# A change to a kernel

A Trainium2 kernel in raw Bass. Each change is traced through the code before it is run; then its result is given, and at the end why.

## The inputs

From the reference program:

~~~python
D_MODEL = 1024
BATCH = 1
SEQ = 2048
DEPTH = 1
DEC_BATCH = 8
DEC_SEQ = 1
PAST_LEN = 2048
PAGE_SIZE = 128
HEAD_DIM_A = 64
N_HEADS_A = D_MODEL // 128
N_KV_A = N_HEADS_A // 4
GROUP_A = N_HEADS_A // N_KV_A
WIDTH_A = N_HEADS_A * HEAD_DIM_A
WINDOW = 128
BLOCK_Q = 128
ROT_DIM = HEAD_DIM_A // 4
ROPE_THETA = 500000.0
HEAD_DIM_B = 128
N_HEADS_B = D_MODEL // 256
WIDTH_B = N_HEADS_B * HEAD_DIM_B
CHUNK_B = 64
EPS = 1e-6
PROJ_SIZES = [WIDTH_A, N_KV_A * HEAD_DIM_A, N_KV_A * HEAD_DIM_A, WIDTH_A,
              WIDTH_B, WIDTH_B, WIDTH_B, WIDTH_B]
D_IN = sum(PROJ_SIZES)
SPLIT_POINTS = [int(s) for s in np.cumsum(PROJ_SIZES)[:-1]]
kernel_name = 'hybrid_swa_sink_hgrn2_gated_merge_adaln_step'
_drawn_inputs = setup_inputs
def setup_inputs(seed: int = 0) -> dict:
    key = jax.random.key(seed)
    ks = jax.random.split(key, 24)
    f32 = jnp.float32
    nrm = lambda k, shape, s: jax.random.normal(k, shape, f32) * s
    D = D_MODEL
    return {
        'x_prompt': nrm(ks[0], (BATCH, SEQ, D), 1.0),
        'x_sample': nrm(ks[1], (DEC_BATCH, DEC_SEQ, D), 1.0),
        'cache_win_k': nrm(ks[2], (DEPTH, DEC_BATCH, WINDOW, N_KV_A, HEAD_DIM_A), 1.0),
        'cache_win_v': nrm(ks[3], (DEPTH, DEC_BATCH, WINDOW, N_KV_A, HEAD_DIM_A), 1.0),
        'state_hgrn': nrm(ks[4], (DEPTH, DEC_BATCH, N_HEADS_B, HEAD_DIM_B, HEAD_DIM_B), 0.3),
        'c_prompt': nrm(ks[5], (BATCH, D), 1.0),
        'c_sample': nrm(ks[6], (DEC_BATCH, D), 1.0),
        'w_ada': nrm(ks[7], (DEPTH, D, 3 * D), 0.5 * D ** -0.5),
        'b_ada': nrm(ks[8], (DEPTH, 3 * D), 0.02),
        'norm_g': 1.0 + nrm(ks[9], (DEPTH, D), 0.05),
        'w_in': nrm(ks[10], (DEPTH, D, D_IN), D ** -0.5),
        'q_norm_g': 1.0 + nrm(ks[11], (DEPTH, HEAD_DIM_A), 0.05),
        'k_norm_g': 1.0 + nrm(ks[12], (DEPTH, HEAD_DIM_A), 0.05),
        'sinks': nrm(ks[13], (DEPTH, N_HEADS_A), 0.5),
        'lb_logits': nrm(ks[14], (DEPTH + 1, WIDTH_B), 0.5),
        'o_norm_g': 1.0 + nrm(ks[15], (DEPTH, HEAD_DIM_B), 0.05),
        'w_merge': nrm(ks[16], (DEPTH, D, 2 * D), D ** -0.5),
        'b_merge': nrm(ks[17], (DEPTH, 2 * D), 0.1),
        'w_proj_a': nrm(ks[18], (DEPTH, WIDTH_A, D), WIDTH_A ** -0.5),
        'w_proj_b': nrm(ks[19], (DEPTH, WIDTH_B, D), WIDTH_B ** -0.5),
        'w_out': nrm(ks[20], (DEPTH, D, D), D ** -0.5),
    }
def setup_inputs(seed=0):
    import zlib
    import numpy as np
    out = dict(_drawn_inputs(seed))
    spreads = {}
    factors = {'q_norm_g': 27.185, 'sinks': 200.0, 'o_norm_g': 5.297, 'b_merge': 6.126}
    for name, (base, spread) in spreads.items():
        noise = np.random.default_rng([zlib.crc32(name.encode()), seed]).standard_normal(out[name].shape)
        drawn = base * np.exp(spread * noise) if base else spread * noise
        out[name] = __import__('jax').numpy.asarray(drawn.astype(out[name].dtype))
    for name, factor in factors.items():
        out[name] = (out[name] * factor).astype(out[name].dtype)
    return out
~~~

## The kernel

This version passes the check below. Parts that the changes do not touch are left out, as marked.

~~~python
import numpy as np
import concourse.bass as bass
from concourse import mybir
from contextlib import ExitStack
F32, F32R, I32, U8 = mybir.dt.float32, mybir.dt.float32r, mybir.dt.int32, mybir.dt.uint8
ALU, ACT, AX = mybir.AluOpType, mybir.ActivationFunctionType, mybir.AxisListType
D, SEQ, NS = 1024, 2048, 8
TB, NIT = 512, 4
P, KT, NT = 128, D // 128, TB // 128
HB = 4
DH, G, M4 = 64, 2, 4
EPS = 1e-6
NEG = -1e30
C_QA, C_KA, C_VA, C_ZA, C_QB, C_FB, C_IB, C_ZB = 0, 512, 640, 768, 1280, 1792, 2304, 2816
V_ADA, V_NG, V_BM, V_LB0, V_LB1, V_OG, NV = 0, 24, 32, 48, 52, 56, 57
def _merges():
    out = [(c, j) for j in range(4) for c in ("ga", "gb")]
    for j in range(8):
        out += [("pa", j), ("pb", j)] + ([("ga", j + 2), ("gb", j + 2)] if 1 < j < 6 else [])
    return out
UNITS = ([("B", t) for t in range(NT)] + [("A", t) for t in range(NT)] + [("za", m) for m in range(4)]
         + [("f", h) for h in range(4)] + [("qb", h) for h in range(4)] + [("ib", t) for t in range(NT)] + [("zb", h) for h in range(4)]
         + _merges()
         + [(o, t) for o in ("o0", "o1", "o2") for t in range(NT)])
NU = len(UNITS)
UIX = {u: n for n, u in enumerate(UNITS)}
OUT_COLS = {"o0": (0, 3), "o1": (3, 3), "o2": (6, 2)}
BLOCKS = ([("q", 3), ("k", 0), ("v", 0)] + [("q", m) for m in range(3)] + [("za", m) for m in range(4)]
          + [("f", h) for h in range(4)] + [("qb", h) for h in range(4)] + [("ib", h) for h in range(4)]
          + [("zb", h) for h in range(4)] + [u for u in _merges() if u[0] != "pb"]
          + [("out", j) for j in range(8)])
NB = len(BLOCKS)
BIX = {u: n for n, u in enumerate(BLOCKS)}
NSLOT, NRAW = 6, 3
SLOT = [n % NSLOT for n in range(22)] + [4, 5, 0, 1]
SLOT[18:22] = [0, 1, 2, 3]
SLOT += [(3 + n) % NSLOT for n in range(24)] + [3, 4, 5, 0, 1, 2, 3, 4]
def unit_blocks(u):
    kind, j = UNITS[u]
    if kind == "A":
        return [BIX[("q", m)] for m in range(3)]
    if kind == "B":
        return [BIX[("q", 3)], BIX[("k", 0)], BIX[("v", 0)]]
    if kind == "ib":
        return [BIX[("ib", h)] for h in range(4)]
    if kind in OUT_COLS:
        c, n = OUT_COLS[kind]
        return [BIX[("out", c + i)] for i in range(n)]
    return [BIX[("pa" if kind == "pb" else kind, j)]]
FIRST_UNIT, FINAL_UNIT = {}, {}
for _u in range(NU):
    for _b in unit_blocks(_u):
        FIRST_UNIT.setdefault(_b, _u)
        FINAL_UNIT[_b] = _u
GROUPS = {0: [["q3", "k0", "v0"], ["q0", "q1", "q2"], ["za0", "za1", "za2", "za3"], ["f0", "f1", "f2", "f3"],
              ["qb0", "qb1", "qb2", "qb3"], ["ib0", "ib1", "ib2", "ib3"], ["zb0", "zb1", "zb2", "zb3"],
              ["ga0", "gb0", "ga1", "gb1"], ["ga2", "gb2", "ga3", "gb3"], ["ga4", "gb4", "ga5", "gb5"],
              ["ga6", "gb6", "ga7", "gb7"]],
          1: [["pa0", "pa1"], ["pa2", "pa3"], ["pa4", "pa5"], ["pa6", "pa7"],
              ["out0", "out1", "out2", "out3"], ["out4", "out5", "out6", "out7"]]}
GROUPS = {it: [[BIX[(n[:-1], int(n[-1]))] for n in g] for g in gs] for it, gs in GROUPS.items()}
EARLY = {BIX[n]: v for n, v in {("q", 3): .5, ("k", 0): .5, ("v", 0): 1, ("q", 0): 2, ("q", 1): 2.5,
                                ("q", 2): 3}.items()}
OUT_AT = (56.5, 57.5, 58, 59.5, 60.5, 61.5, 64.5, 65.5)
SPOT, HOLDER, ATTACH, BURST_AT = [], [], {}, {}
COST = {"A": 3, "B": 3, "pa": 2, "pb": 2, "o0": 3, "o1": 3, "o2": 2}
BEGIN = [0]
for _u in range(NIT * NU):
    BEGIN.append(BEGIN[-1] + COST.get(UNITS[_u % NU][0], 4))
IDEAL, _due = [0] * (NIT * NB), []
for _n in reversed(range(NIT * NB)):
    _t = BEGIN[NU * (_n // NB) + FIRST_UNIT[_n % NB]] - 7
    _due.append(min([_t] + [_t_ - 2.75 for _t_ in _due[-1:]]))
    IDEAL[_n] = max([_u for _u in range(NIT * NU) if BEGIN[_u + 1] <= _due[-1]] + [0])
_holder, _prev = {}, -1
for _n in range(NIT * NB):
    _it, _b = divmod(_n, NB)
    kind, j = BLOCKS[_b]
    _spot = max([SPOT[-1] if SPOT else -1, _n - NRAW if _n < 8 else -1, _holder.get(SLOT[_b], -1),
                 int(IDEAL[_n]) if _n >= 8 else -1])
    if _n - NRAW in BURST_AT and _n >= 8:
        _spot = max(_spot, int(BURST_AT[_n - NRAW] + .5))
    assert _spot < _it * NU + FIRST_UNIT[_b], (_n, _spot)
    SPOT.append(_spot)
    HOLDER.append(_holder.get(SLOT[_b], -1))
    ATTACH.setdefault(_spot, []).append(_n)
    _holder[SLOT[_b]] = _it * NU + FINAL_UNIT[_b]
    if (_n, _b) in [(_n, b) for g in GROUPS.get(_it, []) for b in g]:
        _prev = max(_prev + .5, _spot + 1, NU + 29.5 if _it else 0)
        if _n in EARLY:
            _prev = EARLY[_n]
        if kind == "out":
            _prev = NU + OUT_AT[j]
        BURST_AT[_n] = _prev
        assert kind in ("q", "k", "v", "out") or _prev < _it * NU + FIRST_UNIT[_b] + (1 if _n in EARLY else 0), (_n, _prev)
SIDE, USES, BANK, PARTS = {}, {b: [] for b in ("XA", "XB", "XC", "XD")}, {}, {}
def put(it, u, hf, task, a, bank=None, key=None):
    SIDE.setdefault((it, u, hf), []).append((task, a, bank, key or (it, task, a)))
for _t in range(NT):
    BANK[(-1, "xT", _t)] = "XB" if _t % 2 else "XA"
    USES[BANK[(-1, "xT", _t)]].append((-1, "xT", _t))
SAMPLE_SLOT = {}
S_AT = (18, 20, 23, 26, 28, 31, 33, 36, 38)
def at_half(it, n, *rest):
    put(it, n // 2, n % 2, *rest)
put(0, 0, 0, "xturn", 3)
for it in range(NIT):
# ... lines 108 to 120 left out
    for _t in range(NT):
# ... lines 122 to 126 left out
    for _n in range(9):
        if _n >= 1:
            at_half(it, S_AT[_n], "PT", _n - 1, "XB")
        if _n < 8:
            at_half(it, S_AT[_n], "S", _n, "XA")
        if _n >= 1:
            at_half(it, S_AT[_n] + 1, "PV", _n - 1, "XB")
        if _n < 8:
            at_half(it, S_AT[_n] + 1, "norm", _n)
    put(it, 20, 0, "dg", 0, "XA")
    for _l in range(7):
        at_half(it, 42 + 2 * _l, "level", _l, "XA" if _l % 2 else "XB")
    for _t in range(NT):
        put(it, 28 + _t, 0, "KT", _t, "XC")
        put(it, 28 + _t, 1, "o", _t, "XB")
        put(it, 28 + _t, 1, "st", _t, "XA")
    put(it, 32, 0, "onorm", 0)
    for _t in range(NT):
        at_half(it, 67 + _t, "yT", _t, "XB" if _t % 2 else "XA")
    if it < NIT - 1:
        for _n, _t in enumerate((2, 3, 0, 1)):
            put(it, (40, 41, 46, 47)[_n], 1, "xst", _t)
        put(it, 50, 1, "rstd", 0)
        for _t in range(NT):
            put(it, (55, 56, 63, 65)[_t], 1, "sx_", _t)
            put(it, (60, 61, 64, 66)[_t], 1, "xT", _t, "XB" if _t % 2 else "XA")
            put(it, (61, 63, 65, 67)[_t], 0, "hh", _t)
    if it == 0:
        for _n in range(11):
            _s = SAMPLE_SLOT[(0, _n)] + 1
            put(0, int(_s), int(2 * _s) % 2, "sy" if _n in (0, 1, 5) else "sx", _n, "XC")
        put(0, 33, 0, "sQ", 0, "XC")
        for _r in range(2):
            _u = (43, 52)[_r]
            put(0, _u, 0, "sT", _r, "XC"), put(0, _u + 1, 1, "sS", _r, "XC"), put(0, _u + 3, 0, "snorm", _r)
            put(0, _u + 4, 1, "sP", _r, "XC"), put(0, _u + 6, 0, "sO", _r, "XC")
    if it == 1:
        for _b in range(NS):
            at_half(1, _b + 1, "vB", _b, "XD")
            at_half(1, _b + 2, "so", _b, "XC", (1, "so", 0))
        put(1, 6, 0, "soss", 0, "XC")
        for _n in range(6):
            _s = SAMPLE_SLOT[(1, _n)] + 1
            put(1, int(_s), int(2 * _s) % 2, "sx", _n, "XC")
            if _n >= 4:
                _s += 1 + (_n == 4)
                put(1, int(_s), int(2 * _s) % 2, "sOT", _n - 4, "XC")
for it in range(NIT):
    for u in range(NU):
        for hf in (0, 1):
            for _task, _a, _bank, _key in SIDE.get((it, u, hf), []):
                if _bank:
                    if _key not in BANK:
                        BANK[_key] = _bank
                        USES[_bank].append(_key)
                    PARTS.setdefault(_key, []).append((_task, _a))
USE = {key: n for b in USES for n, key in enumerate(USES[b])}
TH = {(c, j): j for c in ("za", "f", "zb") for j in range(4)}
TH.update({(c, j): (4, 6, 0, 2, 0, 2, 0, 2)[j] + (c == "gb") for j in range(8) for c in ("ga", "gb")})
TH_PREV, _last = {}, {}
for _it in range(NIT):
    for _u in UNITS:
        if _u in TH:
# ... lines 190 to 192 left out
SEMS = (["D0_full", "D1_full", "D0_free", "D1_free"] + [f"X{c}_{w}" for c in "ABCD" for w in ("full", "free")]
# ... lines 194 to 201 left out
class Eng:
    def __init__(self, eng, own, sems):
        self.e, self.own, self.sems = eng, own, sems
        self.n, self.seen, self.at = {}, {}, None
    def wait_ge(self, name, n):
        if n > self.seen.get(name, 0):
            self.e.wait_ge(self.sems[name], n)
            self.seen[name] = n
    def done(self, ins, name=None, at=None, by=1):
        name = name or self.own
        self.n[name] = self.n.get(name, 0) + by
        ins.then_inc(self.sems[name], by)
        self.at = (name, at or self.n[name])
    def settle(self):
        self.wait_ge(*self.at)
    def unit_full(self, it, u):
        self.wait_ge(f"D{u % 2}_full", (it * NU + u) // 2 + 1)
    def unit_left(self, it, kind, j):
        u = UIX[(kind, j)]
        self.wait_ge(f"D{u % 2}_free", (it * NU + u) // 2 + 1)
    def leave(self, ins, it, u):
        self.done(ins, f"D{u % 2}_free", (it * NU + u) // 2 + 1)
    def full(self, *key):
        self.wait_ge(f"{BANK[key]}_full", USE[key] + 1)
    def freed(self, *key):
        self.wait_ge(f"{BANK[key]}_free", USE[key] + 1)
    def free(self, ins, *key):
        self.done(ins, f"{BANK[key]}_free", USE[key] + 1)
def build(nc, A, O):
    ctx = ExitStack()
    with ctx:
        def sb(name, shape, dt=F32):
            return ctx.enter_context(nc.sbuf_tensor(name, shape, dt))
# ... lines 235 to 250 left out
        state = sb("state", [P, HB, P])
        kT = sb("kT", [P, P + TB])
        vtok = sb("vtok", [P, NT + 1, P])
        kbuf = sb("kbuf", [P, NT, 2 * DH])
        h_hi, h_lo = sb("h_hi_t", [P, KT, TB], F32R), sb("h_lo_t", [P, KT, TB], F32R)
        w_raw = sb("w_raw", [P, NRAW, KT, P])
        w_hi, w_lo = sb("w_hi_t", [P, NSLOT, KT, P], F32R), sb("w_lo_t", [P, NSLOT, KT, P], F32R)
        R1 = sb("x_or_AT", [P, 2048])
        x_t = R1[:, :].rearrange("p (s n) -> p s n", s=2)
        AT = R1[:, :].rearrange("p (h n) -> p h n", h=HB)
        grow = R1[:, 0:D]
        first = ExitStack()
        R2 = first.enter_context(nc.sbuf_tensor("p_or_hf", [P, 1024], F32))
        first.close()
        esel_t = sb("esel_t", [P, 1024], F32R)
        p_t = R2[:, :].rearrange("p (m n) -> p m n", m=M4)
        R3 = sb("PT_or_qa", [P, 1024])
        PT = R3[:, :].rearrange("p (a n) -> p a n", a=2)
        hf = [r[:, :].rearrange("p (k n) -> p k n", k=KT) for r in (R2, R3)]
        th = sb("th_t", [P, 4, TB])
        yf = sb("yf_t", [P, 2, TB])
        sqt = th[:, 2:4]
        qa, q3 = (yf[:, :, c:c + w].rearrange("p s (n d) -> p s n d", d=DH) for c, w in ((0, 384), (384, 128)))
        acc = sb("acc_t", [P, TB])
        kst = sb("kst_t", [P, HB, P])
        hS, yS = sb("hS_or_yS", [P, KT, 32]), sb("cT_or_ab", [P, KT, 32])
        srow = sb("srow", [P, TB])
        first = ExitStack()
        rowsS = first.enter_context(nc.sbuf_tensor("rowsS", [8, 1280], F32))
        first.close()
        rowsR = sb("rows_r", [8, 1280], F32R)
        qkS, vS, ibS = rowsS[:, 0:640], rowsS[:, 640:768], rowsS[:, 768:1280]
# ... lines 283 to 285 left out
        AT32 = kst[:, :, :].rearrange("p h (t i) -> p (h t) i", t=NT)
        sq_in = ibS[:, 0:256]
        esel = esel_t[0:8, :].rearrange("p (b n) -> p b n", b=NS)
        ib_hi, ib_lo = rowsR[:, 0:512], rowsR[:, 768:1280]
        qz_b = R3[:, :].rearrange("p (h b c) -> p h b c", h=HB, b=NS)
        vrow, selbc = kst[0:NV, 0], kst[:, 1]
        first = ExitStack()
        s_st = first.enter_context(nc.sbuf_tensor("s_st", [P, NS, HB * P], F32))
        first.close()
        ya_hi, ya_lo = sb("ya_hi_t", [P, 4, TB], F32R), sb("ya_lo_t", [P, 4, TB], F32R)
        first = ExitStack()
        sza = first.enter_context(nc.sbuf_tensor("silu_za", [P, 4, TB], F32))
        ibtok = first.enter_context(nc.sbuf_tensor("ibtok", [P, NT, HB * P], F32))
        first.close()
        first = ExitStack()
        xr = first.enter_context(nc.sbuf_tensor("xr", [P, NT, D], F32))
        first.close()
        yb_hi, yb_lo = sb("yb_hi_t", [P, 4, TB], F32R), sb("yb_lo_t", [P, 4, TB], F32R)
        first = ExitStack()
        qq = first.enter_context(nc.sbuf_tensor("qq", [P, HB, TB], F32))
        ff = first.enter_context(nc.sbuf_tensor("ff", [P, HB, TB], F32))
        kk = first.enter_context(nc.sbuf_tensor("kk", [P, HB, TB], F32))
        qT = first.enter_context(nc.sbuf_tensor("qT_or_szb", [P, M4, TB], F32))
        first.close()
        szb = qT
        y_hi, y_lo = sb("y_hi_t", [P, KT, TB], F32R), sb("y_lo_t", [P, KT, TB], F32R)
        def thx(kind, j):
            n = TH[(kind, j)]
            return th[:, n, :] if n < 4 else (R2, R3)[n // 2 - 2][:, TB * (n % 2):TB * (n % 2) + TB]
        def f32(ap):
            return ap.bitcast(F32)
        sm = sb("sm", [P, 688])
        def small(n, start=[0]):
            a = sm[:, start[0]:start[0] + n]
            start[0] += n
            return a
# ... lines 322 to 330 left out
        def part(n, start=[0]):
            a = sS[:, start[0]:start[0] + n]
            start[0] += n
            return a
# ... lines 335 to 341 left out
        pb = {}
        for b, w in (("D0", 512), ("D1", 512), ("XA", 1024), ("XB", 1024), ("XC", 512), ("XD", 512)):
            pb[b] = ctx.enter_context(nc.psum_tensor(f"ps_{b}", [P, w], F32))
        XA, XB, XC, XD = (pb[b] for b in ("XA", "XB", "XC", "XD"))
        S = {n: ctx.enter_context(nc.semaphore("s_" + n)) for n in SEMS}
        def flat(t, n):
            return t.rearrange("p h n -> p (h n)")[:, 0:n]
        ada = [flat(t, 2 * D) for t in (qq[:, :, :], ff[:, :, :], kk[:, :, :], qT[:, :, :], sza[:, :, :],
                                        ibtok[:, :, :], s_st[:, 0:4], th[:, :, :])]
        gate_w = [ada[k].rearrange("p (k n) -> p k n", k=2) for k in (1, 2, 4, 5)]
        x_p = [x_t[:, 0], x_t[:, 1]] + [s_st[:, 4 + 2 * n:6 + 2 * n].rearrange("p a n -> p (a n)") for n in (0, 1)]
        mod_rows = ada[0]
        cT = yS
        xs_row = R3[0:8, :]
        bg = R1[:, D:2 * D]
        lm_in = acc[:, 0:80]
        w_in, w_merge = A["w_in"][0], A["w_merge"][0]
        w_pa, w_pb, w_out = A["w_proj_a"][0], A["w_proj_b"][0], A["w_out"][0]
        x, xs = A["x_prompt"][0], A["x_sample"][:, 0, :]
        def block_dmas(n):
            kind, j = BLOCKS[n % NB]
            dst = w_raw[:, n % NRAW]
            if kind in ("q", "za"):
                c = (C_QA if kind == "q" else C_ZA) + DH * j
                return [(dst[:, :, DH * g:DH * g + DH],
                         w_in[:, c + 256 * g:c + 256 * g + DH].rearrange("(k p) c -> p k c", p=P))
                        for g in range(G)]
            if kind == "pa":
                cs = slice(P * j, P * j + P)
                return [(dst[DH * g:DH * g + DH, 0:4, :],
# ... lines 372 to 383 left out
        for it in (0, 1):
# ... lines 385 to 390 left out
        def _(sp):
            s = Eng(sp, "none", S)
            def load(dst, src, name, **kw):
                s.done(sp.dma_start(dst, src, **kw), name, by=16)
# ... lines 395 to 398 left out
            def ada_load(k):
                load(ada[k], A["w_ada"][0, P * k:P * k + P, 0:2 * D], f"ada{k}")
# ... lines 401 to 413 left out
            def weights(n):
                if n >= NRAW:
                    s.wait_ge("w_lo", n - NRAW + 1)
                    if n - NRAW in bursts:
                        s.wait_ge(*bursts[n - NRAW])
                for dst, src in block_dmas(n):
                    load(dst, src, f"w_in{n % NRAW}")
            def x_tile(it, t):
                load(x_t[:, t % 2], x[(it + 1) * TB + P * t:(it + 1) * TB + P * t + P, :], f"x_in{t % 2}")
            later = {}
            for it in range(NIT):
                b0 = it * NU
                if it < NIT - 1:
                    later.setdefault(b0 + 33, []).append(("xst", it, 0))
                    later.setdefault(b0 + 43, []).append(("x01", it, 0))
                    later.setdefault(b0 + 60, []).append(("x23", it, 2))
                    later.setdefault(b0 + 61, []).append(("x23", it, 3))
                later.setdefault(b0 + 59, []).append(("xr", it, 0))
                for t in range(NT):
                    if it == NIT - 1:
                        later.setdefault(b0 + 64 + t, []).append(("out1", it, t))
                    later.setdefault(b0 + 68 + t, []).append(("out", it, t))
            later.setdefault(3, []).append(("win", 0, 0))
            later.setdefault(40, []).append(("ckv", 0, 0))
            later.setdefault(50, []).append(("ckv", 0, 1))
            later.setdefault(60, []).append(("sst", 0, 0))
            for b in range(NS):
                later.setdefault(NU + b + 1, []).append(("sso", 1, b))
            later.setdefault(NU + 57, []).append(("xsr", 1, 0))
            later.setdefault(2 * NU + 2, []).append(("ys", 1, 0))
            events = [(u, e) for u in sorted(later) for e in later[u]]
            def event(what, it, a):
                if what == "xst":
                    s.full(it, "o", 3)
# ... lines 448 to 451 left out
                elif what == "x23":
                    s.full(it, "xT", a - 2)
                    x_tile(it, a)
                elif what == "xr":
                    s.unit_full(it, 59)
                    for t in range(NT):
                        r0 = it * TB + P * t
                        load(xr[:, t, :], x[r0:r0 + P, :], f"xr{t}")
                elif what == "out":
                    s.wait_ge("s_o", 4 * it + a + 1)
                    r0 = it * TB + P * a
                    c0 = 768 if it == NIT - 1 else 0
                    load(O[0][0, r0:r0 + P, c0:D], xr[:, a, c0:D], f"out{a}")
                elif what == "out1":
                    s.wait_ge("s_o1", a + 1)
                    r0 = it * TB + P * a
                    load(O[0][0, r0:r0 + P, 0:768], xr[:, a, 0:768], f"out{a}")
                elif what == "win":
                    for n, src in ((5, A["cache_win_k"]), (6, A["cache_win_v"])):
                        load(O[n][0, :, 0:P - 1], src[0, :, 1:P], "fin")
                elif what == "ckv":
                    s.full(0, "PV", 7)
                    s.wait_ge("s_rows", 1)
# ... lines 475 to 481 left out
                        load(ckv[:, n], A[c][0, 4 * a:4 * a + 4].rearrange("b p g d -> p b (g d)"), "ckv")
                    s.wait_ge("s_win", 32)
                    s.wait_ge("ckv", 64 * a + 32)
                    for n in range(2):
                        load(ckv[0:1, n], O[5 + n][0, 4 * a:4 * a + 4, P - 1:P].rearrange("b p g d -> p b (g d)"), "ckv")
                elif what == "sst":
                    s.unit_full(0, 59)
                    for b in range(NS):
                        load(s_st[:, b].rearrange("p (h v) -> p h v", h=HB),
                             A["state_hgrn"][0, b].rearrange("h k v -> k h v"), f"s_st{b}")
                elif what == "sso":
                    s.freed(1, "vB", a)
                    load(O[7][0, a].rearrange("h k v -> k h v"), s_st[:, a].rearrange("p (h v) -> p h v", h=HB),
                         "s_st_out")
                elif what == "xsr":
                    s.wait_ge("s_yb", 1)
                    s.wait_ge("s_win", 32)
                    load(rowsS[:, 0:D], xs, "xsr")
                elif what == "ys":
# ... lines 501 to 523 left out
            for _, e in events:
                event(*e)
            s.wait_ge("k_sc", NIT)
            s.freed(NIT - 1, "st", 3)
            for n, src in ((2, kbuf[:, 3, :]), (3, vtok[:, NT, :])):
                load(O[n][0, 0].rearrange("p g d -> p (g d)"), src, "fin")
            load(O[4][0, 0].rearrange("h k v -> k h v"), state[:, :, :], "fin")
            for t in range(NT):
                s.wait_ge(f"out{t}", 16 * NIT + 16)
            s.wait_ge("s_win", 32)
            s.wait_ge("s_st_out", 16 * NS)
            s.wait_ge("fin", 16 * 6)
        @blk.tensor
        def _(pe):
# ... lines 538 to 556 left out
            def x_turn(it, t, src):
                key = (it, "xT", t)
                bank = pb[BANK[key]]
                s.wait_ge(f"{BANK[key]}_free", USE[key])
                s.wait_ge("xn", 4 * (it + 1) + t + 1)
                for k in range(KT):
                    ins = tr(bank[:, P * k:P * k + P], src[:, P * k:P * k + P], ident[:, :])
                s.done(ins, f"{BANK[key]}_full")
# ... lines 565 to 573 left out
            def dense(it, u, hf_):
# ... lines 575 to 578 left out
                if hf_ == 0:
                    s.wait_ge(f"D{u % 2}_free", (it * NU + u) // 2)
                    s.wait_ge("w_lo", it * NB + blocks[-1] + 1)
                    if u < NT:
                        s.wait_ge("h_lo", 4 * it + u + 1)
# ... lines 584 to 610 left out
            def side(it, task, a, key):
# ... lines 612 to 681 left out
                elif task == "sS":
                    s.freed(0, "sQ", 0)
                    s.freed(0, "sT", a)
                    for b_ in range(4):
                        ins = mm(bank[0:8, P * b_:P * b_ + P], qz[:, 4 * a + b_], kTs[:, b_, :], start=True, stop=True)
                elif task == "sP":
                    s.wait_ge("s_p", a + 1)
                    for b_ in range(4):
                        ins = tr(bank[:, 8 * b_:8 * b_ + 8], ps_s[:, b_, :], ident[0:8, 0:8])
                elif task == "sO":
                    s.freed(0, "sP", a)
                    for b_ in range(4):
                        for g in range(G):
                            ins = mm(bank[DH * g:DH * g + DH, M4 * b_:M4 * b_ + M4], ckv[:, 1, b_, DH * g:DH * g + DH],
                                     pTs[:, 8 * b_ + M4 * g:8 * b_ + M4 * g + M4], start=True, stop=True)
                elif task == "vB":
                    s.wait_ge("s_ib", 1)
                    mm(bank[:, :], esel[:, a, :], ib_hi, start=True, stop=False)
                    ins = mm(bank[:, :], esel[:, a, :], ib_lo, start=False, stop=True)
                elif task == "so":
                    s.freed(1, "vB", a)
                    s.wait_ge("esel", 1)
                    for h in range(HB):
                        ins = mm(bank[32 * h:32 * h + 32, 0:P], qz_b[:, h, a, :], s_st[:, a, P * h:P * h + P],
                                 start=a == 0, stop=a == NS - 1)
                elif task == "soss":
                    s.wait_ge("s_sq", 1)
                    ins = tr(bank[:, 0:P], srow[:, 0:P], ident[:, :])
                elif task == "sOT":
                    s.freed(1, "sx", 4 + a)
                    for c in range(4):
                        ins = tr(bank[0:NS, P * c:P * c + P], oT[:, 4 * a + c, :], ident[:, :])
                elif task == "dg":
                    s.wait_ge("kk", 4 * it + 4)
                    s.unit_left(it, "qb", 3)
                    for n in range(16):
                        h, c = n // NT, P * (n % NT)
                        for g in range(4):
                            r = slice(c + 32 * g, c + 32 * g + 32)
                            ins = mm(bank[32 * g:32 * g + 32, 32 * n:32 * n + 32], kk[:, h, r], qq[:, h, r],
                                     start=True, stop=True)
                elif task == "level":
# ... lines 724 to 801 left out
        def _(act):
            fn = nc.scalar.activation
            s = Eng(act, "act_step", S)
            def split_hi(n):
                s.wait_ge(f"w_in{n % NRAW}", came[n])
                if HOLDER[n] >= 0:
                    s.unit_full(*divmod(HOLDER[n], NU))
                s.done(fn(w_hi[:, SLOT[n % NB]], w_raw[:, n % NRAW], ACT.Copy), "w_hi")
            def squares(src, t, junk):
                for c in range(2):
                    s.wait_ge("xst", s.n.get("xst", 0))
                    s.done(fn(junk, src[:, 512 * c:512 * c + 512], ACT.Square,
                              accum_out=xst[:, 2 * t + c:2 * t + c + 1]), "xst")
            def scale_x(it, t, src):
                s.wait_ge("rstd", it + 2)
                s.done(fn(src, src, ACT.Copy, scale=rst[:, t:t + 1]), "xn")
            def h_high(it, t):
                if it >= 0 and t == 0:
                    s.unit_full(it, UIX[("gb", 7)])
                s.freed(it, "xT", t)
                s.done(fn(h_hi[:, :, P * t:P * t + P], hf[t % 2], ACT.Copy), "h_hi")
# ... lines 823 to 884 left out
            def high(dst, n):
                s.done(fn(dst, yf[:, n % 2, :] if dst.shape[-1] == TB else
                          yf[:, n % 2, :].rearrange("p (m n) -> p m n", m=4), ACT.Copy), "yh", n + 1)
# ... lines 888 to 998 left out
        def _(dve):
            v = nc.vector
            tt, ts, stt, cp = v.tensor_tensor, v.tensor_scalar, v.scalar_tensor_tensor, v.tensor_copy
            s = Eng(dve, "dve_step", S)
            def do(ins, name=None):
                s.done(ins, name)
                s.settle()
            def leave(ins, it, u):
                s.leave(ins, it, u)
                s.settle()
            def free(ins, *key):
                s.free(ins, *key)
                s.settle()
            def bear():
                v.memset(idle[:, :], 0.0)
            def rsqrt(out, a, t, u):
                do(ts(t.bitcast(I32), a.bitcast(I32), 1, None, ALU.logical_shift_right))
                do(ts(out.bitcast(I32), t.bitcast(I32), -1.0, float(0x5F3759DF), ALU.mult, ALU.add))
                for _ in range(3):
                    do(tt(t, out, out, ALU.mult))
                    do(tt(u, t, a, ALU.mult))
                    do(ts(t, u, -0.5, 1.5, ALU.mult, ALU.add))
                    do(tt(out, out, t, ALU.mult))
            def rotate(q, row, n):
                x16 = q[:, :, 0:16].rearrange("p n (c d) -> p n c d", c=2)
                np_ = q.shape[0]
                r1, r2 = rt1[0:np_, 0:n], rt2[0:np_, 0:n]
                row = row[0:np_]
                s.done(tt(r1, x16, row[:, 0:8].unsqueeze(1).unsqueeze(1).broadcast_to([np_, n, 2, 8]), ALU.mult))
                for c in range(2):
                    s.done(tt(r2[:, :, c, :], x16[:, :, 1 - c, :],
                              row[:, 8 + 8 * c:16 + 8 * c].unsqueeze(1).broadcast_to([np_, n, 8]), ALU.mult))
                s.settle()
                return tt(x16, r1, r2, ALU.add)
            def wide(c0, n):
                return vec[:, c0:c0 + KT].unsqueeze(2).broadcast_to([P, KT, n])
            def row_scales(it):
                s.wait_ge("xst", 8 * (it + 2))
                do(tt(xw3, xst[:, 0:8:2], xst[:, 1:8:2], ALU.add))
                do(ts(xw3, xw3, 1.0 / D, EPS, ALU.mult, ALU.add))
                rsqrt(rst, xw3, xw1, xw2)
                do(ts(rst, rst, 1.0, None, ALU.mult), "rstd")
            def modulate(it, t):
                s.full(it, "xT", t)
                s.wait_ge("h_lo", 4 * (it + 1) + t - 1)
                bank = pb[BANK[(it, "xT", t)]]
                for k in range(KT):
                    ins = ts(hf[t % 2][:, k, :], bank[:, P * k:P * k + P], gscale[:, k, 8:9], shift[:, k, 8:9],
                             ALU.mult, ALU.add)
                free(ins, it, "xT", t)
# ... lines 1049 to 1102 left out
            def evac(it, u):
# ... lines 1104 to 1146 left out
                elif kind == "pa":
                    s.unit_left(it, "ga", j)
                    s.unit_full(it, u)
                    leave(stt(acc[:, :], thx("ga", j), 1.0, bank[:, :], ALU.add, ALU.mult), it, u)
                elif kind == "pb":
                    n = 16 * it + 8 + j
                    s.unit_left(it, "gb", j)
                    s.unit_full(it, u)
                    s.wait_ge("yl", n - 1)
                    y, a, b = yf[:, n % 2, :], slice(0, P), slice(P, TB)
                    if j == 7:
                        do(stt(y[:, a], thx("gb", j)[:, a], 1.0, bank[:, a], ALU.add, ALU.mult))
                        s.done(tt(y[:, a], y[:, a], acc[:, a], ALU.add), "y7f")
                        leave(stt(y[:, b], thx("gb", j)[:, b], 1.0, bank[:, b], ALU.add, ALU.mult), it, u)
                        do(tt(y[:, b], y[:, b], acc[:, b], ALU.add), "yf")
                    else:
                        leave(stt(y, thx("gb", j), 1.0, bank[:, :], ALU.add, ALU.mult), it, u)
                        do(tt(y, y, acc[:, :], ALU.add), "yf")
                elif kind in OUT_COLS:
                    c0, w = P * OUT_COLS[kind][0], P * OUT_COLS[kind][1]
                    s.unit_full(it, u)
                    leave(tt(acc[:, 0:w], bank[:, 0:w], gate_bc[:, c0:c0 + w], ALU.mult), it, u)
                    s.wait_ge(f"xr{j}", 16 * (it + 1))
                    do(tt(xr[:, j, c0:c0 + w], xr[:, j, c0:c0 + w], acc[:, 0:w], ALU.add), {"o2": "s_o", "o1": "s_o1" if it == NIT - 1 else None}.get(kind))
            def blocks(a, w):
                r = a[:, :, 0:TB].rearrange("p h (n c r) -> p h n c r", c=2, r=w)
                return r[:, :, :, 0, :], r[:, :, :, 1, :]
            def yf_slot(n):
                s.wait_ge("yl", n - 1)
                return yf[:, n % 2, :].rearrange("p (m n) -> p m n", m=4)
            def side(it, task, a, key):
                if key in USE:
                    bank = pb[BANK[key]]
                if task == "late":
                    s.done(ts(selbc, ones[:, :], sel[:, 8:9], None, ALU.mult))
                    s.wait_ge("p_bg", 16)
                    do(ts(bg, bg, 0.5, None, ALU.mult), "p_late")
                elif task == "gb":
                    s.full(*key)
                    free(stt(gate_bc[:, :], XB[:, :], 0.5, bg, ALU.mult, ALU.add), *key)
                elif task == "gS":
                    s.full(*key)
                    free(tt(gate_s[:, :, :], bank[:, 0:64].rearrange("p (k b) -> p k b", k=KT), wide(V_ADA + 2 * KT, NS),
                            ALU.add), *key)
                    do(ts(gate_s[:, :, :], gate_s[:, :, :], 0.5, None, ALU.mult))
                elif task == "dg":
                    s.full(*key)
# ... lines 1194 to 1363 left out
                    free(stt(yS[:, 0:4, 4 * a:4 * a + 4], bank[:, 0:16].rearrange("p (b m) -> p m b", b=4), 0.5,
                             zaS[:, :, 4 * a:4 * a + 4], ALU.mult, ALU.mult), *key)
                elif task == "vB":
                    s.full(*key)
                    s.wait_ge("s_f", a + 1)
                    for h in range(HB):
                        o = s_st[:, a, P * h:P * h + P]
                        ins = stt(o, bank[:, P * h:P * h + P], kS[:, h, a:a + 1], o, ALU.mult, ALU.add)
                    free(ins, *key)
                elif task == "so" and a == NS - 1:
                    s.full(*key)
                    free(cp(srow[:, 0:P], bank[:, 0:P]), *key)
                    do(tt(srow[:, P:2 * P], srow[:, 0:P], srow[:, 0:P], ALU.mult))
                    do(v.tensor_reduce(u8, srow[:, P:2 * P], AX.X, ALU.add))
                    do(ts(u8, u8, 1.0 / P, EPS, ALU.mult, ALU.add))
                    rsqrt(rs8, u8, t8, mv[:, 0:1])
                    do(ts(srow[:, 0:P], srow[:, 0:P], rs8, None, ALU.mult), "s_sq")
                elif task == "soss":
                    s.full(*key)
                    free(stt(yS[:, 4:8, 0:NS], bank[:, 0:P].rearrange("p (h b) -> p h b", b=32)[:, :, 0:NS],
# ... lines 1384 to 1421 left out
        def _(pool):
            g_ = nc.gpsimd
            s = Eng(pool, "pool_step", S)
            def split_lo(n):
                s.wait_ge("w_hi", n + 1)
                c = SLOT[n % NB]
                for k in range(0, KT, 2):
                    ins = g_.tensor_tensor(w_lo[:, c, k:k + 2], w_raw[:, n % NRAW, k:k + 2], f32(w_hi[:, c, k:k + 2]),
                                           ALU.subtract)
                s.done(ins, "w_lo")
            def h_low(it, t):
                s.wait_ge("h_hi", 4 * (it + 1) + t + 1)
                c = slice(P * t, P * t + P)
                for k in range(0, KT, 2):
                    ins = g_.tensor_tensor(h_lo[:, k:k + 2, c], hf[t % 2][:, k:k + 2], f32(h_hi[:, k:k + 2, c]), ALU.subtract)
                s.done(ins, "h_lo")
            def low(dst, hi, n):
                s.wait_ge("yh", n + 1)
                src = yf[:, n % 2, :]
                if dst.shape[-1] != TB:
                    src = src.rearrange("p (m n) -> p m n", m=4)
                s.done(g_.tensor_tensor(dst, src, f32(hi), ALU.subtract), "yl", n + 1)
# ... lines 1444 to 1447 left out
            for it in range(NIT):
                for u in range(NU):
                    for hf_ in (0, 1):
# ... lines 1451 to 1459 left out
                        for task, a, _, key in SIDE.get((it, u, hf_), []):
                            if task == "at0":
                                if it:
                                    s.full(it - 1, "xT", 3)
                                    s.freed(it - 1, "xT", 3)
                                else:
                                    s.freed(0, "gb", 0)
# ... lines 1467 to 1469 left out
                                s.done(ins, "at0")
                            elif task == "hh":
                                h_low(it, a)
                            elif task == "PV" and a % 2:
                                c = slice(P * (a // 2), P * (a // 2) + P)
                                low(ya_lo[:, :, c], ya_hi[:, :, c], 16 * it + a // 2)
                            elif task == "yT":
                                c = slice(P * a, P * a + P)
                                low(yb_lo[:, :, c], yb_hi[:, :, c], 16 * it + 4 + a)
                            elif task == "vB":
                                s.wait_ge(f"s_st{a}", 16)
                                o = s_st[:, a].rearrange("p (h n) -> p h n", h=HB)
                                s.done(g_.tensor_tensor(o, o, fS[:, :, a:a + 1].broadcast_to([P, HB, P]), ALU.mult), "s_f")
                        if hf_ and UNITS[u][0] == "pb" and UNITS[u][1] < 7:
                            j = UNITS[u][1]
                            low(y_lo[:, j, :], y_hi[:, j, :], 16 * it + 8 + j)
def constants():
    p = np.arange(P)
# ... lines 1488 to 1495 left out
    pos = np.concatenate([np.arange(SEQ).reshape(SEQ // P, P), np.full((1, P), SEQ)]).astype(np.float32)
    ang = (pos[:, :, None] * inv[None, None, :]).astype(np.float32)
    table = np.concatenate([np.cos(ang), -np.sin(ang), np.sin(ang)], -1)
    c["c_rope"] = table.transpose(1, 0, 2).reshape(P, -1)
    key = np.arange(2 * P)
    rel = p[:, None] + P - key[None, :]
    c["c_amask"] = np.where((rel >= 0) & (rel < P), 0.0, NEG)
    lm = np.zeros((P, 5, 16))
# ... lines 1504 to 1511 left out
OUTS = [(1, SEQ, D), (NS, 1, D), (1, 1, P, G, DH), (1, 1, P, G, DH), (1, 1, HB, P, P),
        (1, NS, P, G, DH), (1, NS, P, G, DH), (1, NS, HB, P, P)]
INS = ["x_prompt", "x_sample", "cache_win_k", "cache_win_v", "state_hgrn", "c_prompt", "c_sample", "w_ada",
       "b_ada", "norm_g", "w_in", "q_norm_g", "k_norm_g", "sinks", "lb_logits", "o_norm_g", "w_merge",
       "b_merge", "w_proj_a", "w_proj_b", "w_out"]
def kernel(**inputs):
    import concourse.bacc as bacc
    from concourse.bass_utils import run_bass_kernel_spmd
    nc = bacc.Bacc("TRN2", target_bir_lowering=False, num_devices=1, dynamic_dma_scratch_size=1024)
    arrays = {n: np.ascontiguousarray(inputs[n]) for n in INS}
    arrays.update(constants())
    aps = {n: nc.dram_tensor(f"in_{n}", a.shape, mybir.dt.from_np(a.dtype), kind="ExternalInput").ap()
           for n, a in arrays.items()}
    outs = [nc.dram_tensor(f"out_{n}_dram", s, F32, kind="ExternalOutput").ap() for n, s in enumerate(OUTS)]
    build(nc, aps, outs)
    r = run_bass_kernel_spmd(nc, [{f"in_{n}": a for n, a in arrays.items()}], core_ids=[0])
    return tuple(r.results[0][f"out_{n}_dram"] for n in range(len(OUTS)))
~~~

## The check

Each version is built for the chip and then run in the instruction-level simulator with its race detector on. The run must end, and the outputs must be finite and agree with the reference within bounds. A version can fail by a data race, a semaphore race, a deadlock, NaN or inf, wrong values, a read of memory that it has not written, or a refusal by the build. The simulator fills memory that was never written with NaN and refuses most reads of bytes that still belong to an earlier tile.

## Change 1, to the kernel above

~~~diff
--- before.py
+++ after.py
@@ -21,10 +21,10 @@
 UNITS = ([("B", t) for t in range(NT)] + [("A", t) for t in range(NT)] + [("za", m) for m in range(4)]
          + [("f", h) for h in range(4)] + [("qb", h) for h in range(4)] + [("ib", t) for t in range(NT)] + [("zb", h) for h in range(4)]
          + _merges()
-         + [(o, t) for o in ("o0", "o1", "o2") for t in range(NT)])
+         + [(o, t) for o in ("o0", "o1") for t in range(NT)])
 NU = len(UNITS)
 UIX = {u: n for n, u in enumerate(UNITS)}
-OUT_COLS = {"o0": (0, 3), "o1": (3, 3), "o2": (6, 2)}
+OUT_COLS = {"o0": (0, 4), "o1": (4, 4)}
 BLOCKS = ([("q", 3), ("k", 0), ("v", 0)] + [("q", m) for m in range(3)] + [("za", m) for m in range(4)]
           + [("f", h) for h in range(4)] + [("qb", h) for h in range(4)] + [("ib", h) for h in range(4)]
           + [("zb", h) for h in range(4)] + [u for u in _merges() if u[0] != "pb"]
@@ -32,9 +32,9 @@
 NB = len(BLOCKS)
 BIX = {u: n for n, u in enumerate(BLOCKS)}
 NSLOT, NRAW = 6, 3
-SLOT = [n % NSLOT for n in range(22)] + [4, 5, 0, 1]
+SLOT = [n % NSLOT for n in range(22)] + [4, 5, 2, 3]
 SLOT[18:22] = [0, 1, 2, 3]
-SLOT += [(3 + n) % NSLOT for n in range(24)] + [3, 4, 5, 0, 1, 2, 3, 4]
+SLOT += [n % NSLOT for n in range(24)] + list(range(8))
 def unit_blocks(u):
     kind, j = UNITS[u]
     if kind == "A":
@@ -61,9 +61,9 @@
 GROUPS = {it: [[BIX[(n[:-1], int(n[-1]))] for n in g] for g in gs] for it, gs in GROUPS.items()}
 EARLY = {BIX[n]: v for n, v in {("q", 3): .5, ("k", 0): .5, ("v", 0): 1, ("q", 0): 2, ("q", 1): 2.5,
                                 ("q", 2): 3}.items()}
-OUT_AT = (56.5, 57.5, 58, 59.5, 60.5, 61.5, 64.5, 65.5)
+OUT_AT = (56.5, 57.5, 58, 59.5, 60.5, 61, 61.5, 62.5)
 SPOT, HOLDER, ATTACH, BURST_AT = [], [], {}, {}
-COST = {"A": 3, "B": 3, "pa": 2, "pb": 2, "o0": 3, "o1": 3, "o2": 2}
+COST = {"A": 3, "B": 3, "pa": 2, "pb": 2}
 BEGIN = [0]
 for _u in range(NIT * NU):
     BEGIN.append(BEGIN[-1] + COST.get(UNITS[_u % NU][0], 4))
@@ -76,6 +76,8 @@
 for _n in range(NIT * NB):
     _it, _b = divmod(_n, NB)
     kind, j = BLOCKS[_b]
+    if SLOT[_b] >= NSLOT:
+        _holder[SLOT[_b]] = _it * NU + UIX[("pa", 7)]
     _spot = max([SPOT[-1] if SPOT else -1, _n - NRAW if _n < 8 else -1, _holder.get(SLOT[_b], -1),
                  int(IDEAL[_n]) if _n >= 8 else -1])
     if _n - NRAW in BURST_AT and _n >= 8:
@@ -148,9 +150,9 @@
             put(it, (40, 41, 46, 47)[_n], 1, "xst", _t)
         put(it, 50, 1, "rstd", 0)
         for _t in range(NT):
-            put(it, (55, 56, 63, 65)[_t], 1, "sx_", _t)
-            put(it, (60, 61, 64, 66)[_t], 1, "xT", _t, "XB" if _t % 2 else "XA")
-            put(it, (61, 63, 65, 67)[_t], 0, "hh", _t)
+            put(it, (55, 56, 62, 63)[_t], 1, "sx_", _t)
+            put(it, (60, 61, 63, 64)[_t], 1, "xT", _t, "XB" if _t % 2 else "XA")
+            put(it, (61, 62, 64, 65)[_t], 0, "hh", _t)
     if it == 0:
         for _n in range(11):
             _s = SAMPLE_SLOT[(0, _n)] + 1
@@ -162,9 +164,9 @@
             put(0, _u + 4, 1, "sP", _r, "XC"), put(0, _u + 6, 0, "sO", _r, "XC")
     if it == 1:
         for _b in range(NS):
-            at_half(1, _b + 1, "vB", _b, "XD")
-            at_half(1, _b + 2, "so", _b, "XC", (1, "so", 0))
-        put(1, 6, 0, "soss", 0, "XC")
+            put(1, _b + 2, 0, "vB", _b, "XD")
+            put(1, _b + 3, 0, "so", _b, "XC", (1, "so", 0))
+        put(1, 11, 0, "soss", 0, "XC")
         for _n in range(6):
             _s = SAMPLE_SLOT[(1, _n)] + 1
             put(1, int(_s), int(2 * _s) % 2, "sx", _n, "XC")
@@ -254,7 +256,17 @@
         kbuf = sb("kbuf", [P, NT, 2 * DH])
         h_hi, h_lo = sb("h_hi_t", [P, KT, TB], F32R), sb("h_lo_t", [P, KT, TB], F32R)
         w_raw = sb("w_raw", [P, NRAW, KT, P])
-        w_hi, w_lo = sb("w_hi_t", [P, NSLOT, KT, P], F32R), sb("w_lo_t", [P, NSLOT, KT, P], F32R)
+        s_st, wide_w = [], []
+        for n in ("hi", "lo"):
+            first = ExitStack()
+            first.enter_context(nc.sbuf_tensor(f"six_{n}", [P, NSLOT * KT * P], F32))
+            half = first.enter_context(nc.sbuf_tensor(f"s_st_{n}", [P, NS // 2, HB * P], F32))
+            s_st += [half[:, b] for b in range(NS // 2)]
+            wide_w.append(half)
+            first.close()
+            wide_w.append(sb(f"w_{n}_t", [P, NSLOT + 2, KT, P], F32R))
+        st_a, w_hi, st_b, w_lo = wide_w
+        ya_hi, ya_lo = (w[:, NSLOT:].rearrange("p s k c -> p (s k c)").rearrange("p (m n) -> p m n", m=4) for w in (w_hi, w_lo))
         R1 = sb("x_or_AT", [P, 2048])
         x_t = R1[:, :].rearrange("p (s n) -> p s n", s=2)
         AT = R1[:, :].rearrange("p (h n) -> p h n", h=HB)
@@ -289,10 +301,6 @@
         ib_hi, ib_lo = rowsR[:, 0:512], rowsR[:, 768:1280]
         qz_b = R3[:, :].rearrange("p (h b c) -> p h b c", h=HB, b=NS)
         vrow, selbc = kst[0:NV, 0], kst[:, 1]
-        first = ExitStack()
-        s_st = first.enter_context(nc.sbuf_tensor("s_st", [P, NS, HB * P], F32))
-        first.close()
-        ya_hi, ya_lo = sb("ya_hi_t", [P, 4, TB], F32R), sb("ya_lo_t", [P, 4, TB], F32R)
         first = ExitStack()
         sza = first.enter_context(nc.sbuf_tensor("silu_za", [P, 4, TB], F32))
         ibtok = first.enter_context(nc.sbuf_tensor("ibtok", [P, NT, HB * P], F32))
@@ -347,9 +355,9 @@
         def flat(t, n):
             return t.rearrange("p h n -> p (h n)")[:, 0:n]
         ada = [flat(t, 2 * D) for t in (qq[:, :, :], ff[:, :, :], kk[:, :, :], qT[:, :, :], sza[:, :, :],
-                                        ibtok[:, :, :], s_st[:, 0:4], th[:, :, :])]
+                                        ibtok[:, :, :], st_a[:, :, :], th[:, :, :])]
         gate_w = [ada[k].rearrange("p (k n) -> p k n", k=2) for k in (1, 2, 4, 5)]
-        x_p = [x_t[:, 0], x_t[:, 1]] + [s_st[:, 4 + 2 * n:6 + 2 * n].rearrange("p a n -> p (a n)") for n in (0, 1)]
+        x_p = [x_t[:, 0], x_t[:, 1]] + [st_b[:, 2 * n:2 * n + 2].rearrange("p a n -> p (a n)") for n in (0, 1)]
         mod_rows = ada[0]
         cT = yS
         xs_row = R3[0:8, :]
@@ -431,14 +439,14 @@
                 later.setdefault(b0 + 59, []).append(("xr", it, 0))
                 for t in range(NT):
                     if it == NIT - 1:
-                        later.setdefault(b0 + 64 + t, []).append(("out1", it, t))
-                    later.setdefault(b0 + 68 + t, []).append(("out", it, t))
+                        later.setdefault(b0 + 60 + t, []).append(("out1", it, t))
+                    later.setdefault(b0 + 64 + t, []).append(("out", it, t))
             later.setdefault(3, []).append(("win", 0, 0))
             later.setdefault(40, []).append(("ckv", 0, 0))
             later.setdefault(50, []).append(("ckv", 0, 1))
-            later.setdefault(60, []).append(("sst", 0, 0))
+            later.setdefault(NU, []).append(("sst", 0, 0))
             for b in range(NS):
-                later.setdefault(NU + b + 1, []).append(("sso", 1, b))
+                later.setdefault(NU + b + 2, []).append(("sso", 1, b))
             later.setdefault(NU + 57, []).append(("xsr", 1, 0))
             later.setdefault(2 * NU + 2, []).append(("ys", 1, 0))
             events = [(u, e) for u in sorted(later) for e in later[u]]
@@ -460,12 +468,12 @@
                 elif what == "out":
                     s.wait_ge("s_o", 4 * it + a + 1)
                     r0 = it * TB + P * a
-                    c0 = 768 if it == NIT - 1 else 0
+                    c0 = 512 if it == NIT - 1 else 0
                     load(O[0][0, r0:r0 + P, c0:D], xr[:, a, c0:D], f"out{a}")
                 elif what == "out1":
                     s.wait_ge("s_o1", a + 1)
                     r0 = it * TB + P * a
-                    load(O[0][0, r0:r0 + P, 0:768], xr[:, a, 0:768], f"out{a}")
+                    load(O[0][0, r0:r0 + P, 0:512], xr[:, a, 0:512], f"out{a}")
                 elif what == "win":
                     for n, src in ((5, A["cache_win_k"]), (6, A["cache_win_v"])):
                         load(O[n][0, :, 0:P - 1], src[0, :, 1:P], "fin")
@@ -485,13 +493,13 @@
                     for n in range(2):
                         load(ckv[0:1, n], O[5 + n][0, 4 * a:4 * a + 4, P - 1:P].rearrange("b p g d -> p b (g d)"), "ckv")
                 elif what == "sst":
-                    s.unit_full(0, 59)
+                    s.unit_full(0, NU - 1)
                     for b in range(NS):
-                        load(s_st[:, b].rearrange("p (h v) -> p h v", h=HB),
+                        load(s_st[b].rearrange("p (h v) -> p h v", h=HB),
                              A["state_hgrn"][0, b].rearrange("h k v -> k h v"), f"s_st{b}")
                 elif what == "sso":
                     s.freed(1, "vB", a)
-                    load(O[7][0, a].rearrange("h k v -> k h v"), s_st[:, a].rearrange("p (h v) -> p h v", h=HB),
+                    load(O[7][0, a].rearrange("h k v -> k h v"), s_st[a].rearrange("p (h v) -> p h v", h=HB),
                          "s_st_out")
                 elif what == "xsr":
                     s.wait_ge("s_yb", 1)
@@ -702,7 +710,7 @@
                     s.freed(1, "vB", a)
                     s.wait_ge("esel", 1)
                     for h in range(HB):
-                        ins = mm(bank[32 * h:32 * h + 32, 0:P], qz_b[:, h, a, :], s_st[:, a, P * h:P * h + P],
+                        ins = mm(bank[32 * h:32 * h + 32, 0:P], qz_b[:, h, a, :], s_st[a][:, P * h:P * h + P],
                                  start=a == 0, stop=a == NS - 1)
                 elif task == "soss":
                     s.wait_ge("s_sq", 1)
@@ -1167,7 +1175,7 @@
                     s.unit_full(it, u)
                     leave(tt(acc[:, 0:w], bank[:, 0:w], gate_bc[:, c0:c0 + w], ALU.mult), it, u)
                     s.wait_ge(f"xr{j}", 16 * (it + 1))
-                    do(tt(xr[:, j, c0:c0 + w], xr[:, j, c0:c0 + w], acc[:, 0:w], ALU.add), {"o2": "s_o", "o1": "s_o1" if it == NIT - 1 else None}.get(kind))
+                    do(tt(xr[:, j, c0:c0 + w], xr[:, j, c0:c0 + w], acc[:, 0:w], ALU.add), "s_o" if kind == "o1" else "s_o1" if it == NIT - 1 else None)
             def blocks(a, w):
                 r = a[:, :, 0:TB].rearrange("p h (n c r) -> p h n c r", c=2, r=w)
                 return r[:, :, :, 0, :], r[:, :, :, 1, :]
@@ -1367,7 +1375,7 @@
                     s.full(*key)
                     s.wait_ge("s_f", a + 1)
                     for h in range(HB):
-                        o = s_st[:, a, P * h:P * h + P]
+                        o = s_st[a][:, P * h:P * h + P]
                         ins = stt(o, bank[:, P * h:P * h + P], kS[:, h, a:a + 1], o, ALU.mult, ALU.add)
                     free(ins, *key)
                 elif task == "so" and a == NS - 1:
@@ -1478,7 +1486,7 @@
                                 low(yb_lo[:, :, c], yb_hi[:, :, c], 16 * it + 4 + a)
                             elif task == "vB":
                                 s.wait_ge(f"s_st{a}", 16)
-                                o = s_st[:, a].rearrange("p (h n) -> p h n", h=HB)
+                                o = s_st[a].rearrange("p (h n) -> p h n", h=HB)
                                 s.done(g_.tensor_tensor(o, o, fS[:, :, a:a + 1].broadcast_to([P, HB, P]), ALU.mult), "s_f")
                         if hf_ and UNITS[u][0] == "pb" and UNITS[u][1] < 7:
                             j = UNITS[u][1]
~~~

### Trace

**Step 1. Hunks in order.**
- `UNITS`, `OUT_COLS`: three output column groups become two of 4 blocks.
- `SLOT`: zb takes 4, 5, 2, 3, merges take `n % 6`, out takes 0..7.
- `OUT_AT`, `COST`: new burst times and costs.
- `_holder` seeded for slots 6 and 7 with `pa7`.
- `sx_`/`xT` of tiles 2 and 3 and `hh` of tiles 1 to 3 move earlier (XA, XB, R1, R2/R3).
- `vB`/`so` go from half units to whole units; `soss` goes to unit 11 (XD, XC).
- `s_st` is split into two halves laid under slots 6 and 7 of `w_hi`/`w_lo`; `ya_hi`/`ya_lo` become views of those slots.
- `ada[6]` and `x_p` use the halves.
- `out`, `out1`, `sst`, `sso` events move; the column split goes from 768 to 512.
- PE, DVE and Pool index `s_st[b]`; `s_o`/`s_o1` are renamed by kind.

**Step 2. Unit and block numbers.** Before the outs there are 28 + 32 = 60 units, so `NU` = 68, even, and `(it * NU + u) // 2` stays consistent with `u % 2`. o0 is 60..63 and o1 is 64..67. `pa7` is 58 and `pb7` is 59, so `unit_full(it, 59)` still names pb7. Blocks: 26 + 24 + 8, and SLOT has the same length. A 4-block group is 512 columns, which exactly fits D0/D1 and `acc`.

**Step 3. Are the slots free in time?** The last merge blocks hold slot 0 gb6 (51), 1 pb5 (53), 2 ga7 (54), 3 gb7 (55), 4 pb6 (57), 5 pb7 (59). out3 needs a spot of at least 57 by out0's burst, below 60. out4 needs at least 58, out5 59, out6 60 (out3's burst at 59.5), out7 61 (out4's burst at 60.5), all below 64. The burst times 60.5, 61, 61.5, 62.5 follow those spots. The assertion `_spot < _it * NU + FIRST_UNIT[_b]` is met by these bounds.

**Step 4. Layout.** `six_hi` is 6·8·128 = 6144 columns and the half is 4·512 = 2048. `w_hi_t` is 8192 columns from the same base, so the half lies on slots 6 and 7. `w[:, NSLOT:]` flattens to 2048 = 4·512, the shape of ya. Formerly `s_st` (4096 columns) lay under `ya_hi` then `ya_lo`, so the `st_a`/`ya_hi` and `st_b`/`ya_lo` sharing is unchanged. Space shrinks or holds.

**Step 5. Out weights over ya and states.** Could out6 overwrite `ya_hi` while pa reads it? `split_hi` waits `unit_full(*divmod(HOLDER[n], NU))` with holder 58, and pa7 is the last ya reader; `split_lo` waits `w_hi`. The state load must follow the o1 reads of slots 6 and 7: `s.unit_full(0, NU - 1)` waits for unit 67, and matmuls complete in program order. That closes it. PE reaches unit 67 without the state loads, so that wait forms no cycle; the SP loop that interleaves weights and events is left out.

**Step 6. ya of iteration 1 over the states.** ya tile 0 comes after PV 1: `at_half(it, S_AT[2] + 1)` = half 24, unit 12. The last `so` is at unit 10, earlier on PE. The outgoing `sso` DMA of sample 7 follows `freed(1, "vB", 7)`; the wait on `s_st_out` before ya's write is in left-out lines, and no printed line settles it.

**Step 7. x tiles.** Tile 2: `x23` waits for xT 0 (60, half 1), scale at 62, transpose at 63, `hh` at 64. `modulate` for t = 2 waits `h_lo` for tile 0, issued by Pool at 61. Tile 3: load after xT 1 at 61, scale 63, transpose 64, modulate waits for tile 1's low at 62, `hh` 65. Each wait points at an earlier position, so there is no cycle.

**Step 8. Moved `vB`/`so`.** `vB` b is now at unit b + 2, half 0, and `so` b at b + 3, half 0. So vB 0 is at 2, vB 7 at 9; so 0 at 3, so 3 at 6, so 7 at unit 10, half 0. Before, so 7 sat at half 9, unit 4. What else uses its operands at unit 10? It reads `qz_b[:, h, a, :]`, and `qz_b = R3[...]` with 4·8·32 = 1024 columns. `PT = R3[...]` too.

**Step 9. PT against so 7.** `at_half(it, S_AT[1], "PT", 0, "XB")` with `S_AT[1]` = 20 gives unit 10, half 0, the same cell. `put` appends, and the PT loop runs before the `it == 1` puts, so the list has PT 0 and S 1 before so 7. PE therefore transposes PT 0, raises `XB_full`, and only later issues the four `so` matmuls. PV 0, at half 21, needs PT 0's copy in R3. The evacuation of XB into `PT` starts from `full(PT 0)`, which says nothing about so 7. For b = 7, `qz_b` lies at columns 224..255, 480..511, 736..767 and 992..1023. `p_t` has four maps and XB is 1024 wide, so a PT copy of all eight 128-blocks covers them; either 512-column half already covers two. In the old order all `so` matmuls preceded PT 0 on PE, so its full signal ordered the write after them.

**Step 10. Does another wait cover it?** The printed `so` waits are `freed(1, "vB", a)` and `esel`, both on PE's side. The consumer's signal is XC full, awaited by DVE in `task == "so" and a == NS - 1`, which stands after PT 0 in the same list. The PT evacuation lines are left out; its natural wait is XB full. A wait for XC full before it is not shown. The dense wait of unit 10 does not order R3 either. The overlap stands: a write of R3 and PE's read are unordered.

**Step 11. Scratch at the same place.** DVE's so 7 work calls `rsqrt(rs8, u8, t8, mv[:, 0:1])`, now just after S 1 at (1, 10, 0). `mv` is defined in left-out lines. If it carries S 1's maxima to the exponent, this would clobber them too. Not settled by printed lines.

**Step 12. The rest.** `soss` at 11 follows `s_sq` from unit 10 and its XC use follows so's. `fS`, `kS` and `s_st[a]` keep their writers. `s_o` is raised by o1 on every iteration, and `s_o1` by o0 on the last only, matching `out` and `out1` with 512 columns each.

**Step 13. Weighing.** The storage move and output regrouping hold on the printed lines. The delay of `so` into PT's cell breaks an order that PE position supplied, on every schedule since no increment links them. It is met in iteration 1 at unit 10, before any output comparison. The possible `mv` clobber ranks below. The expected result is a race report on R3, with the unseen evacuation wait as the remaining doubt.

Verdict before the run: it fails with a data race (chance of passing: 17 in 100).

### Result

The version failed with a data race.

~~~text
RaceCondition: Single-core race (core 0)
WRITE(p_or_hf) without proper synchronization with prior op READ(esel_t) which is PE instruction #3074, but this WRITE is only synchronized with PE instructions through #3068.
Prior Instruction I-4307 :  PE Matmult out=[dt.float32@ps_XD_set:[[512, 128], [1, 512]]] in=[dt.float32r@rows_r_set+768:[[1280, 8], [1, 512]], dt.float32r@esel_t_set+896:[[1024, 8], [1, 128]]] start_tensor_calc=False stop_tensor_calc=True tile_size=(32, 128) tile_position=(0, 0)  update:S[s_XD_full]++1
Current Instruction I-14715 : DVE TENSOR_TENSOR_REDUCE_ADD_MAX out=[dt.float32@p_or_hf_set+768:[[1024, 128], [1, 256]], dt.float32@sm_set+3:[[688, 128], [1, 1]]] in=[dt.float32@ps_XA_set+768:[[1024, 128], [1, 256]], dt.float32@amask_set:[[256, 128], [1, 256]], dt.float32@sink_b_set+5:[[8, 128], [1, 1]], dt.float32@sm_set+407:[[688, 128], [1, 1]]] isa_opcode=174 verify=True op_name=TENSOR_TENSOR_REDUCE_ADD_MAX rd1_en=True subdim=0 shape=CustomDveShape.TTSS imm2=0.0 row=1 perf_max=0 stateful=False 
~~~

## Trying a fix

The message names the write as `p_or_hf` (`R2`), columns 768 to 1023, by DVE, and the prior read as `esel_t`, columns 896 to 1023, by PE #3074. That read is `vB` 7's second matmul; DVE had waited only through #3068. `esel_t` reuses the bytes of `R2`. Change 1 puts `vB` 7 at unit 9, half 0, where `S_AT[0]` = 18 already puts `S` 0. The list holds `S` 0 first, so XA full precedes `vB` 7. `so` 7 slips likewise: it is listed behind `PT` 0 at unit 10 and reads `R3`. Its `rsqrt` also writes `mv`, likely `S` scratch. All `vB` and `so` must precede half 18. Half units cure all three; each `vB` b must also stay no later than its `sso` position, unit b + 2.

~~~diff
--- before.py
+++ after.py
@@ -165,6 +165,6 @@
     if it == 1:
         for _b in range(NS):
-            put(1, _b + 2, 0, "vB", _b, "XD")
-            put(1, _b + 3, 0, "so", _b, "XC", (1, "so", 0))
+            at_half(1, _b + 4, "vB", _b, "XD")
+            at_half(1, _b + 5, "so", _b, "XC", (1, "so", 0))
         put(1, 11, 0, "soss", 0, "XC")
         for _n in range(6):
~~~

`vB` now runs at halves 4 to 11 and `so` at 5 to 12, so XA full of `S` 0 at half 18 follows every read of `esel_t` and `qz_b`, and `so` 7's `rsqrt` precedes `S` 0 on DVE. `vB` 0 stays at unit 2, the others come earlier, and no `sso` wait moves ahead of its producer. The state loads need only unit 67. Left-out puts on XC and the new weight and `ya` overlaps remain the doubt. Chance of passing: 74 in 100.

The patched version passed the check.

The run confirms that the reported race is gone; the patched version was not run on a chip. The patch cures it, keeps the new storage and output grouping, and gives up the one-unit spacing of the state additions. The suspected `R3` fault had no run of its own. "All `vB` and `so` must precede half 18" holds for `vB`; printed lines ask `so` only to precede `PT` 0, half 20. The `mv` reason and the `sso` limit guess at left-out lines.

## Why change 1 failed

The rule comes from the message and the code: a wait for a PE instruction's increment does not order a PE read issued later. Before change 1, `at_half(1, _b + 1, "vB", _b, "XD")` put the last selector read at half 8, unit 4, ahead of S 0 on PE. XA full therefore covered that read. The Trainium skill's page "Trainium Architecture — The Big Picture" calls unsynchronized concurrent access to the same memory a real hazard, so a chip could read overwritten selector values; that was not run.

The trace in hindsight. The outcome was reached by a neighbouring pair, not the reported one. Step 8 decided it: it placed vB 7 at unit 9 but asked only what `so` reads, so `esel_t` and S 0 at half 18 were missed. Step 13 is false in "It is met in iteration 1 at unit 10": the race met is at unit 9, in `R2`. Its "The expected result is a race report on R3" is false too.

Steps 9 and 10 rested on the left-out PT evacuation. Neither the message nor the pass settles their `R3` race, since the patched version puts so 7 at half 12, before PT 0. It also puts so 7 before S 0, so step 11's `mv` doubt is avoided, not answered. The pass clears step 6's doubt in the simulator.

To carry over. When a task is moved later in a static schedule, list every operand it reads, find each aliased buffer's next writer, and check whether some wait of that writer, direct or through other engines, rests on an increment ordered after the moved read; an increment of an instruction issued before the read does not cover it. Compare order inside a shared cell too.
